# A change to a kernel

A Trainium2 kernel in raw Bass. Each change is traced through the code before it is run; then its result is given, and at the end why.

## The inputs

From the reference program:

~~~python
D_MODEL = 1024
BATCH = 1
SEQ = 256
DEPTH = 2
CHUNK = 64
Q_BLOCK = 128
EPS = 1e-6
N_MOD = 6
MLA_HEADS = 8
MLA_NOPE = 64
MLA_ROPE = 32
MLA_V = 64
Q_LORA = 256
KV_LORA = 128
ROPE_BASE = 10000.0
SB_HEADS = 8
SB_HEAD_DIM = 64
MLA_WIDTH = MLA_HEADS * MLA_V
SB_WIDTH = SB_HEADS * SB_HEAD_DIM
MIX_WIDTH = MLA_WIDTH + SB_WIDTH
IN_COLS = Q_LORA + KV_LORA + MLA_ROPE + 3 * SB_WIDTH
SPLIT_POINTS = (Q_LORA, Q_LORA + KV_LORA, Q_LORA + KV_LORA + MLA_ROPE,
                Q_LORA + KV_LORA + MLA_ROPE + SB_WIDTH,
                Q_LORA + KV_LORA + MLA_ROPE + 2 * SB_WIDTH)
D_FF = 2560
N_EXPERTS = 8
TOP_K = 2
D_FF_EXPERT = 3584
N_DENSE = (DEPTH + 1) // 2
N_MOE = DEPTH // 2
kernel_name = 'hymba_mla_stickbreaking_moe_adaln_chunk_causal'
_drawn_inputs = setup_inputs
def setup_inputs(seed: int = 0) -> dict:
    key = jax.random.key(seed)
    ks = jax.random.split(key, 24)
    f32 = jnp.float32
    def nrm(k, shape, scale):
        return jax.random.normal(k, shape, f32) * scale
    def gain(k, shape):
        return 1.0 + 0.1 * jax.random.normal(k, shape, f32)
    offset = jax.random.randint(ks[2], (BATCH, 1), 0, 64) * CHUNK
    positions = (offset + jnp.arange(SEQ, dtype=jnp.int32)[None, :]).astype(jnp.int32)
    return {
        'x': nrm(ks[0], (BATCH, SEQ, D_MODEL), 1.0),
        'c': nrm(ks[1], (BATCH, D_MODEL), 1.0),
        'positions': positions,
        'w_ada': nrm(ks[3], (DEPTH, D_MODEL, N_MOD * D_MODEL), 0.5 * D_MODEL ** -0.5),
        'b_ada': nrm(ks[4], (DEPTH, N_MOD * D_MODEL), 0.02),
        'g_mix': gain(ks[5], (DEPTH, D_MODEL)),
        'g_ffn': gain(ks[6], (DEPTH, D_MODEL)),
        'w_in': nrm(ks[7], (DEPTH, D_MODEL, IN_COLS), D_MODEL ** -0.5),
        'g_q_lat': gain(ks[8], (DEPTH, Q_LORA)),
        'w_uq': nrm(ks[9], (DEPTH, Q_LORA, MLA_HEADS * (MLA_NOPE + MLA_ROPE)), Q_LORA ** -0.5),
        'g_kv_lat': gain(ks[10], (DEPTH, KV_LORA)),
        'w_ukv': nrm(ks[11], (DEPTH, KV_LORA, MLA_HEADS * (MLA_NOPE + MLA_V)), KV_LORA ** -0.5),
        'g_grp_mla': gain(ks[12], (DEPTH, MLA_WIDTH)),
        'g_grp_sb': gain(ks[13], (DEPTH, SB_WIDTH)),
        'w_out': nrm(ks[14], (DEPTH, MIX_WIDTH, D_MODEL), MIX_WIDTH ** -0.5),
        'w_ff_gate': nrm(ks[15], (N_DENSE, D_MODEL, D_FF), D_MODEL ** -0.5),
        'w_ff_up': nrm(ks[16], (N_DENSE, D_MODEL, D_FF), D_MODEL ** -0.5),
        'w_ff_down': nrm(ks[17], (N_DENSE, D_FF, D_MODEL), D_FF ** -0.5),
        'w_router': nrm(ks[18], (N_MOE, D_MODEL, N_EXPERTS), D_MODEL ** -0.5),
        'b_router': nrm(ks[19], (N_MOE, N_EXPERTS), 0.01),
        'w_ex_gate': nrm(ks[20], (N_MOE, N_EXPERTS, D_MODEL, D_FF_EXPERT), D_MODEL ** -0.5),
        'w_ex_up': nrm(ks[21], (N_MOE, N_EXPERTS, D_MODEL, D_FF_EXPERT), D_MODEL ** -0.5),
        'w_ex_down': nrm(ks[22], (N_MOE, N_EXPERTS, D_FF_EXPERT, D_MODEL), D_FF_EXPERT ** -0.5),
        'g_final': gain(ks[23], (D_MODEL,)),
    }
def setup_inputs(seed=0):
    import zlib
    import numpy as np
    out = dict(_drawn_inputs(seed))
    spreads = {}
    factors = {'g_q_lat': 3.918, 'b_router': 7.861}
    for name, (base, spread) in spreads.items():
        noise = np.random.default_rng([zlib.crc32(name.encode()), seed]).standard_normal(out[name].shape)
        drawn = base * np.exp(spread * noise) if base else spread * noise
        out[name] = __import__('jax').numpy.asarray(drawn.astype(out[name].dtype))
    for name, factor in factors.items():
        out[name] = (out[name] * factor).astype(out[name].dtype)
    return out
~~~

## The kernel

This version passes the check below. Parts that the changes do not touch are left out, as marked.

~~~python
from contextlib import ExitStack
from itertools import islice
import numpy as np
import concourse.bass as bass
from concourse import mybir
ALU = mybir.AluOpType
ACT = mybir.ActivationFunctionType
AX = mybir.AxisListType
F32 = mybir.dt.float32
F32R = mybir.dt.float32r
I32 = mybir.dt.int32
U32 = mybir.dt.uint32
P = 128
EPS = 1e-6
CHUNK = 64
MASKED = -1e30
ROPE_BASE = 10000.0
EXP_LN = "natural_log_exp_and_others"
ABSENT = 4096.0
RAW = 7
SPLIT = 3
UNIT = 2048
TURN = (6.28125, float(np.float32(0.0019350051879882812)), float(2 * np.pi - 6.28125 - 0.0019350051879882812))
ROUND = 12582912.0
PI_IN = 3.1415925
def trunk_kernel(nc, x_in, c_in, positions, w_ada, b_ada, g_mix, g_ffn, w_in, g_q_lat, w_uq, g_kv_lat,
                 w_ukv, g_grp_mla, g_grp_sb, w_out, w_ff_gate, w_ff_up, w_ff_down, w_router, b_router,
                 w_ex_gate, w_ex_up, w_ex_down, g_final, out):
    L, D, _ = w_ada.shape
    T = x_in.shape[1]
    G = T // P
    KD = D // P
    QL, KVL = g_q_lat.shape[1], g_kv_lat.shape[1]
    MW, SW = g_grp_mla.shape[1], g_grp_sb.shape[1]
    HD = 64
    H = SW // HD
    QW = w_uq.shape[2] // H
    RO = QW - HD
    RH = RO // 2
    LAT = QL + KVL + RO
    FF = w_ff_gate.shape[2]
    E, FE = w_ex_gate.shape[1], w_ex_gate.shape[3]
    FC, EC = FF // 512, FE // 512
    assert (L, G, KD, H, E) == (2, 2, 8, 8, 8) and MW == H * HD and KVL == P and QL == 2 * P
    stream = []
    ends = {}
    def end(name, use):
        ends[name] = sum(s[3] == use for s in stream)
    def k_rows(w, half, c0, n):
        return w[half * 512:(half + 1) * 512, c0:c0 + n].rearrange("(k p) n -> p k n", p=P)
    def add_ada(l, c, half):
        stream.append((k_rows(w_ada[l], half, c * 512, 512), 4, 512, "dve"))
    def add_cols(name, w, c0, n):
        for half in range(2):
            stream.append((k_rows(w, half, c0, n), 4, n, "split"))
        end(name, "split")
    def add_ff(kind, c, half):
        if kind == "down":
            r0 = c * 512 + half * 256
            stream.append((w_ff_down[0][r0:r0 + 256, :].rearrange("(k p) n -> p k n", p=P), 2, 1024, "split"))
        else:
            w = w_ff_gate if kind == "gate" else w_ff_up
            stream.append((k_rows(w[0], half, c * 512, 512), 4, 512, "split"))
        if half == 1:
            end((kind, c), "split")
    def ffn_order(chunks):
        o = []
        for c in range(chunks):
            o += [("gate", c, 0), ("gate", c, 1), ("up", c, 0), ("up", c, 1)]
            if c > 0:
                o += [("down", c - 1, 0), ("down", c - 1, 1)]
        return o + [("down", chunks - 1, 0), ("down", chunks - 1, 1)]
    order = ffn_order(EC)
    ff_order = ffn_order(FC)
    chunks = [(0, c) for c in range(12)] + [(1, c) for c in (0, 1, 2, 3, 6, 7, 8, 9, 4, 5, 10, 11)]
    IN_FF = range(10, 20)
    ada_units = [(l, c, half) for l, c in chunks for half in range(2)]
    FF_FIRST = 3
    ff_ada = {j: 1 for j in range(FF_FIRST, len(ff_order) - 1) if j % 4}
    ff_ada[FF_FIRST] = 2
    for u in ada_units[:8]:
        add_ada(*u)
    for l in range(L):
        ada = iter(ada_units[8:2 * IN_FF.start] if l == 0 else ada_units[2 * IN_FF.stop:])
        def add_next_ada(n):
            for u in islice(ada, n):
                add_ada(*u)
        def add_half(w, c0, n, half):
            stream.append((k_rows(w, half, c0, n), 4, n, "split"))
        add_cols(("lat", l), w_in[l], 0, LAT)
        add_cols(("v", l), w_in[l], LAT + 2 * SW, SW)
        add_next_ada(1)
        for half in range(2):
            add_half(w_in[l], LAT, SW, half)
            add_next_ada(1)
        end(("q", l), "split")
        stream.append((w_uq[l].rearrange("(k p) n -> p k n", p=P), 2, H * QW, "pe"))
        end(("uq", l), "pe")
        add_half(w_in[l], LAT + SW, SW, 0)
        add_next_ada(1)
        stream.append((w_ukv[l].rearrange("(k p) n -> p k n", p=P), 1, 2 * MW, "pe"))
        end(("ukv", l), "pe")
        add_half(w_in[l], LAT + SW, SW, 1)
        end(("k", l), "split")
        add_next_ada(1 if l == 0 else 0)
        for c in range(2):
            for half in range(2):
                add_half(w_out[l], c * 512, 512, half)
                if (c, half) == (0, 0) and l == 0:
                    add_next_ada(1)
                if (c, half) == (1, 0):
# ... lines 112 to 114 left out
        if l == 0:
            n_ff = len(stream)
            done = 2 * IN_FF.start
            for j, u in enumerate(ff_order):
                add_ff(*u)
                for _ in range(ff_ada.get(j, 0)):
                    add_ada(*ada_units[done])
                    done += 1
            assert done == 2 * IN_FF.stop
            n_second = len(stream)
    N0 = len(stream)
    split_at = {}
    counts = {"split": 0, "pe": 0, "dve": 0}
    for n, s in enumerate(stream):
        split_at[n] = counts[s[3]]
        counts[s[3]] += 1
    units_of = {use: [n for n, s in enumerate(stream) if s[3] == use] for use in counts}
    S0 = counts["split"]
    NU = len(order)
    at = {u: j for j, u in enumerate(order)}
    def sb_heads(i):
        return [i, i + 2, i + 4, i + 6] if i < 2 else [4 * ((i - 2) // 2) + (i - 2) % 2 + a for a in (0, 2)]
    assert NU % RAW == 0 and NU % SPLIT == 0
    with ExitStack() as ctx:
        def sb(name, shape, dt=F32, where=None):
            return (where or ctx).enter_context(nc.sbuf_tensor(name, shape, dt))
        def sem(name):
            return ctx.enter_context(nc.semaphore(name))
        bank = [ctx.enter_context(nc.psum_tensor(f"bank{i}", [P, 512], F32)) for i in range(8)]
# ... lines 144 to 153 left out
        early.close()
        h_hi = sb("h_hi", [P, KD, T], F32R)
        h_lo = sb("h_lo", [P, KD, T], F32R)
        ident = sb("ident", [P, P])
        ones = sb("ones", [P, P])
        from_here = sb("from_here", [P, P])
        before = sb("before", [P, P])
# ... lines 161 to 164 left out
        cols2 = sb("cols2", [P, 32])
# ... lines 166 to 255 left out
        vec_used = sem("vec_used"); crossed = sem("crossed"); mod_done = sem("mod_done"); gate_done = sem("gate_done")
# ... lines 257 to 281 left out
        ONE_LAYER = 3
        block = ctx.enter_context(nc.Block())
        def unit_view(n):
            _, k, cols, _ = stream[n]
            return raw[:, n % RAW, 0:k * cols].rearrange("p (k n) -> p k n", k=k)
        def unit_wait(eng, n):
            eng.wait_ge(unit_in[n % RAW], 16 * (n // RAW + 1))
        @block.sync
        def _(sp):
            def load(n):
                if n >= RAW:
                    old = n - RAW
                    sp.wait_ge({"split": lo_done, "pe": plain_used, "dve": vec_used}[stream[old][3]], split_at[old] + 1)
                sp.dma_start(unit_view(n), stream[n][0]).then_inc(unit_in[n % RAW], 16)
            r1 = b_ada.rearrange("l (r p) -> (l r) p", p=P)
            nb = L * 6 * KD
# ... lines 298 to 338 left out
            sp.dma_start(br[:, :], b_router[0:1, :].to_broadcast([P, E])).then_inc(router_in, 16)
            sp.wait_ge(plain_used, counts["pe"])
            sp.wait_ge(vec_used, counts["dve"])
            sp.wait_ge(lo_done, S0)
            with sp.Fori(0, E) as q:
# ... lines 344 to 354 left out
        def _(pool):
            n = 0
            for t in (ident, from_here, before, chunked, strict, ones, slot_no):
                if t is slot_no:
                    pool.iota(t[:, :], pattern=[[1, P]], base=0, channel_multiplier=0,
                              allow_small_or_imprecise_dtypes=True).then_inc(pool_own, 1)
                else:
                    pool.memset(t[:, :], 1.0 if t in (ones, from_here, before) else 0.0).then_inc(pool_own, 1)
# ... lines 363 to 380 left out
        def _(act_e):
            own = [0]
            def link(ins):
                ins.then_inc(act_own, 1)
                own[0] += 1
                act_e.wait_ge(act_own, own[0])
            def hi(s):
                n = units_of["split"][s]
                words = stream[n][1] * stream[n][2]
                unit_wait(act_e, n)
                if s >= SPLIT:
                    act_e.wait_ge(split_used, s - SPLIT + 1)
                act_e.activation(w_hi[:, s % SPLIT, 0:words], raw[:, n % RAW, 0:words], ACT.Copy).then_inc(hi_done, 1)
            def rstd_of(m, n):
                act_e.wait_ge(var_done, m + 1)
                link(act_e.activation(rstd[:, 0:n], squares[:, 0:n], ACT.Ln))
                act_e.activation(rstd[:, 0:n], rstd[:, 0:n], ACT.Exp, scale=-0.5).then_inc(rstd_done, 1)
            def evacuate(m, dst, gain, shift):
                for k in range(KD):
                    if k % 2 == 0:
                        act_e.wait_ge(h_tp, 4 * m + k // 2 + 1)
                    src = bank[k // 2][:, (k % 2) * T:(k % 2 + 1) * T]
                    if shift is None:
                        act_e.activation(dst[:, k, :], src, ACT.Copy, scale=gain(k)).then_inc(hf_done, 1)
                    else:
                        act_e.activation(dst[:, k, :], src, ACT.Identity, bias=shift(k), scale=gain(k)).then_inc(hf_done, 1)
# ... lines 407 to 409 left out
            for l in range(L):
# ... lines 411 to 437 left out
                def out_of_psum(i):
                    act_e.wait_ge(split_used, ends["q" if i < 2 else "k", l])
                    dst = (q_sbt if i < 2 else k_sbt)[:, 2 * (i % 2):2 * (i % 2) + 2, :]
                    act_e.activation(dst, bank[4 + i][:, :].rearrange("p (a t) -> p a t", t=T), ACT.Copy,
                                     scale=HD ** -0.5 if i < 2 else 1.0).then_inc(qk_done, 1)
# ... lines 443 to 459 left out
                for b in range(3):
                    col = 8 + 2 * l + b if b < 2 else 12 + l
                    src = bank[0][:, b * T:(b + 1) * T] if b < 2 else bank[1][:, 0:T]
                    act_e.activation(lat_t[:, b, :], src, ACT.Copy, scale=cols2[:, col:col + 1]).then_inc(latt_done, 1)
                out_of_psum(0)
                out_of_psum(1)
                act_e.wait_ge(plain_used, ends["uq", l])
                for g in range(G):
                    bq = 2 if g == 0 else 0
# ... lines 469 to 472 left out
                hi(s); s += 1
                act_e.wait_ge(plain_used, ends["ukv", l])
                for i in range(2):
                    kv = bank[2 + i][:, :].rearrange("p (h c) -> p h c", c=P)
# ... lines 477 to 544 left out
            def evacuate_rows(done):
                for i in range(2):
                    act_e.activation(ye_hi[:, i * 512:(i + 1) * 512], bank[4 + i][:, :], ACT.Copy).then_inc(done, 1)
            def evacuate_gathered(q, half):
                act_e.wait_ge(hg_ready, q * 2 + (half + 1))
                for k in range(4 * half, 4 * half + 4):
                    act_e.activation(hgf[:, k, :], bank[6 + k // 4][:, (k % 4) * P:(k % 4 + 1) * P], ACT.Identity,
                                     bias=mod[:, 1, 1, 0, k:k + 1], scale=mod[:, 1, 1, 1, k:k + 1]).then_inc(hgf_done, 1)
            def evacuate_selection(q):
                act_e.wait_ge(sw_tp, q + 1)
                act_e.activation(sel_t[:, :], bank[3][:, 0:T], ACT.Copy).then_inc(sw_done, 1)
            def expert(q):
                def hi_e(j):
                    act_e.wait_ge(unit_in[(N0 + j) % RAW], q * (16 * NU // RAW) + 16 * ((N0 + j) // RAW + 1))
                    act_e.wait_ge(split_used, q * NU + (S0 + j - SPLIT + 1))
                    act_e.activation(w_hi[:, (S0 + j) % SPLIT, :], raw[:, (N0 + j) % RAW, :], ACT.Copy).then_inc(hi_done, 1)
                def silu(c):
                    act_e.wait_ge(split_used, q * NU + (S0 + at["gate", c, 1] + 1))
                    act_e.activation(e_act[:, :], bank[0][:, :], ACT.Silu).then_inc(esilu, 1)
                def high_t(c):
                    act_e.wait_ge(e_tp, q * EC + (c + 1))
                    act_e.activation(e_hi[:, c % 2, :, :], bank[2][:, :].rearrange("p (k t) -> p k t", t=P),
                                     ACT.Copy).then_inc(ehi_done, 1)
# ... lines 568 to 600 left out
        def _(dve):
            own = [0]
            def link(ins):
                ins.then_inc(dve_own, 1)
                own[0] += 1
                dve.wait_ge(dve_own, own[0])
            def lo(s):
                n = units_of["split"][s]
                words = stream[n][1] * stream[n][2]
                dve.wait_ge(hi_done, s + 1)
                dve.tensor_tensor(w_lo[:, s % SPLIT, 0:words], raw[:, n % RAW, 0:words],
                                  w_hi[:, s % SPLIT, 0:words].bitcast(F32), ALU.subtract).then_inc(lo_done, 1)
            nsq = [0]
            def variance(cols):
                nsq[0] += cols[-1][1]
                dve.wait_ge(sq_done, nsq[0])
                for i, (a, b, w) in enumerate(cols):
                    ins = dve.tensor_scalar(squares[:, a:b], squares[:, a:b], 1.0 / w, EPS, ALU.mult, ALU.add)
                    if i + 1 < len(cols):
                        link(ins)
                ins.then_inc(var_done, 1)
            def split_operand(m, src):
                for j in range(4):
                    dve.wait_ge(hf_done, 8 * m + 2 * j + 2)
                    part = slice(2 * j, 2 * j + 2)
                    dve.tensor_copy(h_hi[:, part, :], src[:, part, :]).then_inc(h_done, 1)
                    dve.wait_ge(h_done, 8 * m + 2 * j + 1)
                    dve.tensor_tensor(h_lo[:, part, :], src[:, part, :], h_hi[:, part, :].bitcast(F32),
                                      ALU.subtract).then_inc(h_done, 1)
            def normalise(norm):
                dve.wait_ge(rstd_done, norm + 1)
                for g in range(G):
                    dve.tensor_scalar(y[:, g, :], x[:, g, :], rstd[:, g:g + 1], None, ALU.mult).then_inc(y_done, 1)
            def mod_shift(l, i, b, c0):
                p0 = l * 48 + 24 * i
                dve.tensor_tensor(mod[:, l, i, 0, :], bank[b][:, c0:c0 + KD], cols1[:, p0:p0 + KD], ALU.add).then_inc(mod_done, 1)
            def mod_gain(l, i, b, c0):
                p0 = l * 48 + 24 * i + KD
                gcol = 96 + 16 * i + 8 * l
                link(dve.tensor_tensor(modt[:, i, :], bank[b][:, c0:c0 + KD], cols1[:, p0:p0 + KD], ALU.add))
                dve.scalar_tensor_tensor(out=mod[:, l, i, 1, :], in0=modt[:, i, :], scalar=1.0,
                                         in1=cols1[:, gcol:gcol + KD], op0=ALU.add, op1=ALU.mult).then_inc(mod_done, 1)
            def gate_half(b, r, gate, half, bias, biases):
                dve.wait_ge(crossed, r + 1)
                dve.wait_ge(bias_in, 16 * biases)
                c = slice(half * 512, (half + 1) * 512)
                dve.tensor_tensor(gate[:, c], bias, bank[b][:, :], ALU.add).then_inc(gate_done, 1)
            vec = [0]
            def sum_unit():
                n = units_of["dve"][vec[0]]
                r, half = vec[0] // 2, vec[0] % 2
                vec[0] += 1
                w = unit_view(n)
                unit_wait(dve, n)
                if r not in IN_FF:
                    dst = ring_sum[:, r % 2, :]
                    if r >= 2 and half == 0:
                        dve.wait_ge(crossed, r - 1)
                else:
                    dst = ff_sum[:, r - IN_FF.start, :]
                for k in range(4):
                    ck = cols2[:, 4 * half + k:4 * half + k + 1]
                    if half == 0 and k == 0:
                        ins = dve.tensor_scalar(dst, w[:, k, :], ck, None, ALU.mult)
                    else:
                        ins = dve.scalar_tensor_tensor(out=dst, in0=w[:, k, :], scalar=ck, in1=dst, op0=ALU.mult, op1=ALU.add)
                    if k < 3:
                        link(ins)
                ins.then_inc(vec_used, 1)
                if half == 0:
                    dve.wait_ge(vec_used, vec[0])
            def add_gated(gate, used, ready, product, halves=(0, 1)):
                for c in halves:
                    for g in range(G):
                        i = 2 * c + g
                        if i in ready:
                            dve.wait_ge(quarter_done, ready[i])
                        else:
                            dve.wait_ge(split_used, used[c])
                        cs = slice(c * 512, (c + 1) * 512)
                        link(dve.tensor_tensor(product(i % 2), bank[4 + i][:, :], gate[:, cs], ALU.mult))
                        dve.tensor_tensor(x[:, g, cs], x[:, g, cs], product(i % 2), ALU.add).then_inc(x_done, 1)
# ... lines 683 to 696 left out
                                                      op0=ALU.mult, op1=ALU.add))
                link(dve.tensor_scalar(rest[:, 1, :, :], rest[:, 1, :, :], float(np.pi / 2), None, ALU.add))
                dve.tensor_scalar(rest[:, :, :, :], rest[:, :, :, :], PI_IN, -PI_IN, ALU.min, ALU.max).then_inc(angles, 1)
                dve.wait_ge(trig_done, 1)
                for i in range(2):
                    half = slice(i * RH, (i + 1) * RH)
                    dve.tensor_copy(cos2[:, :, 0, half], trig[:, 1, :, :]).then_inc(trig2, 1)
                    dve.tensor_scalar(sin2[:, :, 0, half], trig[:, 0, :, :], -1.0 if i == 0 else 1.0, None, ALU.mult).then_inc(trig2, 1)
            dve.wait_ge(cols_tp, 1)
            dve.tensor_copy(cols1[:, :], bank[0][:, 0:P]).then_inc(cols_done, 1)
            dve.tensor_copy(cols2[:, 0:30], bank[0][:, P:P + 30]).then_inc(cols_done, 1)
            dve.wait_ge(cols_done, 2)
            for _ in range(4):
                sum_unit()
            variance([(0, 2, D)])
            normalise(0)
            for _ in range(4):
                sum_unit()
            s = 0
            for l in range(L):
                m = ONE_LAYER * l
                RM = 4 if l == 0 else IN_FF.stop
                if l == 0:
                    dve.wait_ge(crossed, 4)
                    mod_shift(0, 0, 4, 0)
                    mod_gain(0, 0, 4, KD)
                    lo(s); s += 1
                    split_operand(m, hf)
                    lo(s); s += 1
                    lo(s); s += 1
                    rotation_angles()
                else:
                    variance([(0, 2, D)])
                    normalise(4 * l)
                    dve.wait_ge(crossed, IN_FF.stop)
                    for i in range(2):
                        mod_shift(1, i, 2, 2 * KD * i)
                        mod_gain(1, i, 2, 2 * KD * i + KD)
                    split_operand(m, hf)
                    lo(s); s += 1
                for _ in range(2):
                    lo(s); s += 1
                    sum_unit()
                variance([(0, 2, QL), (2, 4, KVL)])
                dve.wait_ge(rstd_done, 4 * l + 2)
                if l == 0:
                    dve.wait_ge(trig2, 4)
# ... lines 744 to 747 left out
                lo(s); s += 1
                sum_unit()
                for g in range(G):
                    kr = lat[:, g, QL + KVL:LAT]
# ... lines 752 to 760 left out
                lo(s); s += 1
                sum_unit()
                gate_half(6, RM, gate_m, 0, gate_m[:, 0:512], 2 + l)
                gate_half(7, RM + 1, gate_m, 1, gate_m[:, 512:1024], 2 + l)
                lo(s); s += 1
                if l == 0:
                    sum_unit()
                dve.wait_ge(qtok_done, 4 * (l + 1))
                for g in range(G):
# ... lines 770 to 779 left out
                if l == 0:
                    sum_unit()
                dve.wait_ge(plain_used, ends["ukv", l])
                for i in range(2):
                    kv = bank[i][:, :].rearrange("p (h c) -> p h c", c=P)
# ... lines 785 to 792 left out
                for i in range(6 + 2):
# ... lines 794 to 806 left out
                    if i < 6:
# ... lines 808 to 820 left out
                        heads = 4 if i < 2 else 2
                        w = 512 // heads
                        c0 = 4 * i if i < 2 else H + 2 * (i - 2)
                        pr = probs[:, i % 2, :].rearrange("p (h k) -> p h k", k=w)
                        mk = chunked[:, T - w:T].rearrange("p (o k) -> p o k", o=1).to_broadcast([P, heads, w])
                        link(dve.tensor_tensor(pr, bank[4][:, :].rearrange("p (h k) -> p h k", k=w), mk, ALU.add))
                        dve.tensor_reduce(neg_max[:, c0:c0 + heads], pr, AX.X, ALU.max, negate=True).then_inc(max_done, 1)
                    if i == 3:
                        lo(s); s += 1
                    if i < 2 and l == 0:
                        sum_unit()
                    if i == 3 and l == 0:
                        dve.wait_ge(crossed, 8)
                        mod_shift(0, 1, 7, 0)
                    if 1 <= i <= 6:
                        j = i - 1
                        t = 6 * l + j
                        dve.wait_ge(p_tp, t + 1)
                        if j >= 2:
                            dve.wait_ge(mpv_done, t - 1)
                        dve.tensor_copy(probs_t[:, j % 2, :], bank[5][:, :]).then_inc(pt_done, 1)
                dve.wait_ge(p_done, 16 * (l + 1))
                link(dve.reciprocal(recip[:, :], sums[:, :]))
                dve.wait_ge(mpv_done, 6 * (l + 1))
                for g in range(G):
# ... lines 846 to 857 left out
                        dve.tensor_scalar(part, part, rstd[:, 2 * g + i:2 * g + i + 1], None, ALU.mult).then_inc(y_done, 1)
                split_operand(m + 1, hf)
                sum_unit()
                sum_unit()
                lo(s); s += 1
                sum_unit()
                sum_unit()
                dve.wait_ge(gate_done, 2 if l == 0 else 6)
                for c in range(2):
                    add_gated(gate_m, (ends["out", l, 0], ends["out", l, 1]), {0: 5 * l + 1, 2: 5 * l + 2},
                              lambda i: probs[:, i, :], (c,))
                    if (l, c) == (0, 0):
                        dve.wait_ge(crossed, 10)
                        mod_gain(0, 1, 0, 0)
                if l == 1:
                    for half in range(2):
                        gate_half(half, RM + 2 + half, gate_f, half, gate_f[:, half * 512:(half + 1) * 512], 4)
                variance([(0, 2, D)])
                normalise(4 * l + 3)
                if l == 0:
                    lo(s); s += 1
                    split_operand(m + 2, hfn)
                    lo(s); s += 1
                    lo(s); s += 1
                    def gated_ff(c):
                        dve.wait_ge(silu_done, 2 * c + 2)
                        dve.wait_ge(split_used, ends["up", c])
                        for i in range(2):
                            link(dve.tensor_tensor(act[:, 2 * i:2 * i + 2, :], act[:, 2 * i:2 * i + 2, :],
                                                   bank[2 + i][:, :].rearrange("p (k t) -> p k t", t=T), ALU.mult))
                        if c >= 2:
                            dve.wait_ge(split_used, ends["down", c - 2])
                        dve.tensor_copy(a_hi[:, c % 2, :, :], act[:, :, :]).then_inc(a_done, 1)
                        dve.wait_ge(a_done, 2 * c + 1)
                        dve.tensor_tensor(a_lo[:, c % 2, :, :], act[:, :, :], a_hi[:, c % 2, :, :].bitcast(F32),
                                          ALU.subtract).then_inc(a_done, 1)
                    for j, (kind, c, half) in enumerate(ff_order):
                        if j >= FF_FIRST:
                            lo(s); s += 1
                        for _ in range(ff_ada.get(j, 0)):
                            sum_unit()
                        if (kind, c, half) == ("gate", 1, 1):
                            gated_ff(0)
                        if (kind, half) == ("down", 1) and c + 1 < FC:
                            gated_ff(c + 1)
                    for half in range(2):
# ... lines 904 to 949 left out
            def select(slot):
                for g in range(G):
                    dve.tensor_scalar(sel[:, g, :], slot_no[:, :], slot[:, g:g + 1], None, ALU.is_equal).then_inc(sel_done, 1)
            def low_rows(i, done):
                c = slice(i * 512, (i + 1) * 512)
                dve.tensor_tensor(ye_lo[:, c], bank[4 + i][:, :], ye_hi[:, c].bitcast(F32), ALU.subtract).then_inc(done, 1)
            def add_rows(i, done):
                g, half = i // 2, i % 2
                a = acc[:, g, half * 512:(half + 1) * 512]
                dve.scalar_tensor_tensor(out=a, in0=bank[6 + i % 2][:, :], scalar=w_before[:, g:g + 1], in1=a,
                                         op0=ALU.mult, op1=ALU.add).then_inc(done, 1)
            def split_gathered(q):
                for i in range(2):
                    dve.wait_ge(hgf_done, q * KD + (4 * i + 4))
                    part = slice(4 * i, 4 * i + 4)
                    dve.tensor_copy(hg_hi[:, part, :], hgf[:, part, :]).then_inc(hg_done, 1)
                    dve.wait_ge(hg_done, q * 4 + (2 * i + 1))
                    dve.tensor_tensor(hg_lo[:, part, :], hgf[:, part, :], hg_hi[:, part, :].bitcast(F32),
                                      ALU.subtract).then_inc(hg_done, 1)
# ... lines 969 to 980 left out
            def expert(q):
                def lo_e(j):
                    dve.wait_ge(hi_done, q * NU + (S0 + j + 1))
                    sl = (S0 + j) % SPLIT
                    dve.tensor_tensor(w_lo[:, sl, :], raw[:, (N0 + j) % RAW, :], w_hi[:, sl, :].bitcast(F32),
                                      ALU.subtract).then_inc(lo_done, 1)
                def gated(c):
                    dve.wait_ge(esilu, q * EC + (c + 1))
                    dve.wait_ge(split_used, q * NU + (S0 + at["up", c, 1] + 1))
                    dve.tensor_tensor(e_act[:, :], e_act[:, :], bank[1][:, :], ALU.mult).then_inc(ea_done, 1)
                def low_t(c):
                    dve.wait_ge(ehi_done, q * EC + (c + 1))
                    dve.tensor_tensor(e_lo[:, c % 2, :, :], bank[2][:, :].rearrange("p (k t) -> p k t", t=P),
                                      e_hi[:, c % 2, :, :].bitcast(F32), ALU.subtract).then_inc(elo_done, 1)
                for j, (kind, c, half) in enumerate(order):
# ... lines 996 to 1002 left out
                    if (kind, c, half) == ("up", 0, 0):
                        for i in range(4):
                            dve.wait_ge(sc_ready, q * 4 + (i + 1))
                            add_rows(i, acc_done)
                    if (kind, half) == ("up", 1) and c > 0:
                        low_t(c - 1)
                    if (kind, c, half) == ("gate", 1, 1):
                        gated(0)
                    if (kind, c, half) == ("down", 3, 1):
# ... lines 1012 to 1016 left out
                        select(now)
                    if (kind, half) == ("down", 1) and c + 1 < EC:
                        gated(c + 1)
                    if (kind, c, half) == ("down", EC - 1, 0):
# ... lines 1021 to 1054 left out
        def _(pe):
            mm = pe.matmul
            def product(o, lh, ll, rh, rl, first, last):
                mm(o, lh, rh, start=first, stop=False, skip_group_check=True)
                mm(o, lh, rl, start=False, stop=False, skip_group_check=True)
                return mm(o, ll, rh, start=False, stop=last, skip_group_check=True)
            plain = [0]
            def plain_unit():
                n = units_of["pe"][plain[0]]
                plain[0] += 1
                unit_wait(pe, n)
                return unit_view(n)
            def across(r, b, c0=None):
                pe.wait_ge(vec_used, 2 * r + 2)
                src = ff_sum[:, r - IN_FF.start, :] if r in IN_FF else ring_sum[:, r % 2, :]
                if c0 is None:
                    last = mm(bank[b][:, :], ones[:, :], src, start=True, stop=True)
                else:
                    for j in range(4):
                        last = mm(bank[b][:, c0 + j:c0 + j + 1], src[:, j * P:(j + 1) * P], ones[:, 0:1], start=True,
                                  stop=True, skip_group_check=True)
                last.then_inc(crossed, 1)
            s = [0]
            def split_unit():
                n = units_of["split"][s[0]]
                _, k, cols, _ = stream[n]
                sl = s[0] % SPLIT
                s[0] += 1
                pe.wait_ge(lo_done, s[0])
                f = lambda w: w[:, sl, 0:k * cols].rearrange("p (k n) -> p k n", k=k)
                return f(w_hi), f(w_lo)
            def transposes(m, ready):
                pe.wait_ge(y_done, ready)
                for j in range(4):
                    for a in range(2):
                        for g in range(G):
                            k = 2 * j + a
                            last = pe.transpose(bank[j][:, a * T + g * P:a * T + (g + 1) * P], y[:, g, k * P:(k + 1) * P],
                                                ident[:, :])
                    last.then_inc(h_tp, 1)
            def operand_slices(m, kk):
                if m is not None and kk % 2 == 0:
                    pe.wait_ge(h_done, 8 * m + kk + 2)
            def rows_product(banks, cols, m=None, by_group=False):
                for half in range(2):
                    wh, wl = split_unit()
                    for g in range(G):
                        for k in range(4):
                            kk = 4 * half + k
                            if g == 0:
                                operand_slices(m, kk)
                            last = product(bank[banks + g][:, 0:cols], h_hi[:, kk, g * P:(g + 1) * P],
                                           h_lo[:, kk, g * P:(g + 1) * P], wh[:, k, :], wl[:, k, :], kk == 0, kk == 7)
                        if by_group and (half, g) == (1, 0):
                            last.then_inc(quarter_done, 1)
                    last.then_inc(split_used, 1)
            def columns_half(b0, half, m=None):
                wh, wl = split_unit()
                for j in range(4):
                    for k in range(4):
                        kk = 4 * half + k
                        if j == 0:
                            operand_slices(m, kk)
                        o = bank[b0 + j // 2][:, (j % 2) * T:(j % 2 + 1) * T]
                        js = slice(j * P, (j + 1) * P)
                        last = product(o, wh[:, k, js], wl[:, k, js], h_hi[:, kk, :], h_lo[:, kk, :],
                                       kk == 0 and j % 2 == 0, kk == 7)
                last.then_inc(split_used, 1)
            def columns_product(b0, m=None):
                columns_half(b0, 0, m)
                columns_half(b0, 1, m)
            pe.wait_ge(consts, 5)
            pe.wait_ge(c_silu, 1)
            pe.wait_ge(small_in, 16 * 8)
            pe.transpose(bank[0][:, 0:P], rows1[:, :], ident[:, :])
            pe.transpose(bank[0][:, P:P + 30], rows2[0:30, :], ident[0:30, 0:30]).then_inc(cols_tp, 1)
            pe.wait_ge(cols_done, 2)
            across(0, 4, 0)
            across(1, 4, 4)
            transposes(0, 2)
            across(2, 4, 8)
            across(3, 4, 12)
            normed = 0
            for l in range(L):
                m = ONE_LAYER * l
                RM = 4 if l == 0 else IN_FF.stop
                normed += 2
                if l > 0:
                    for n in range(8):
                        across(12 + n, 2, 4 * n)
                    pe.wait_ge(mod_done, 8)
                    transposes(m, normed)
                rows_product(0, LAT, m)
                rows_product(2, 512)
                columns_half(4, 0)
                across(RM, 6)
                pe.wait_ge(latn_done, 4 * (l + 1))
                pe.wait_ge(lat_done, 2 * (l + 1))
# ... lines 1153 to 1158 left out
                columns_half(4, 1)
                uq = plain_unit()
                pe.wait_ge(latt_done, 3 * (l + 1))
                pe.wait_ge(vsb_done, 2 * (l + 1))
                for g in range(G):
                    bq = 2 if g == 0 else 0
                    for i, (a, w) in enumerate(((0, 5 * QW), (5 * QW, 3 * QW))):
                        for k in range(2):
                            last = mm(bank[bq + i][:, 0:w], lat_t[:, k, g * P:(g + 1) * P], uq[:, k, a:a + w],
                                      start=k == 0, stop=k == 1)
                last.then_inc(plain_used, 1)
                across(RM + 1, 7)
                pe.wait_ge(gate_done, 2 if l == 0 else 6)
                columns_half(6, 0)
                ukv = plain_unit()
                pe.wait_ge(qtok_done, 4 * (l + 1))
                for g in range(G):
                    bk = 2 if g == 0 else 0
                    for i in range(2):
                        last = mm(bank[bk + i][:, :], lat_t[:, 2, g * P:(g + 1) * P], ukv[:, 0, i * 512:(i + 1) * 512],
                                  start=True, stop=True)
                last.then_inc(plain_used, 1)
                columns_half(6, 1)
                for i in range(8):
# ... lines 1183 to 1199 left out
                if l == 0:
                    across(6, 7, 0)
                for i in range(6 + 3):
                    t = 6 * l + i
                    if i < 6:
                        if i >= 1:
                            pe.wait_ge(zm_done, t)
                        for a, h in enumerate(sb_heads(i)):
                            pp = slice((h % 2) * HD, (h % 2 + 1) * HD)
                            kb, qs, w = (1, slice(P, T), P) if i < 2 else (0, slice(0, T), T)
                            last = mm(bank[0][:, a * w:(a + 1) * w], k_sbt[pp, h // 2, kb * P:(kb + 1) * P],
                                      q_sbt[pp, h // 2, qs], start=(a == 0), stop=True, skip_group_check=True)
                        last.then_inc(z_ready, 1)
# ... lines 1213 to 1318 left out
            pe.wait_ge(router_in, 32)
            pe.wait_ge(hf_done, KD * L * ONE_LAYER)
            for k in range(KD):
                last = mm(bank[4][0:E, 0:T], wr[:, k, :], hfm[:, k, :], start=k == 0, stop=k == KD - 1)
# ... lines 1323 to 1332 left out
            mm(o(2), ones[:, :], chosen[:, 0, :], start=False, stop=False, skip_group_check=True)
            mm(o(2), ones[:, :], chosen[:, 1, :], start=False, stop=True, skip_group_check=True).then_inc(pos_ready, 1)
            def gather(q):
                pe.wait_ge(sel_done, q * 2 + 2)
                for k in range(KD):
                    for g in range(G):
                        last = mm(bank[6 + k // 4][:, (k % 4) * P:(k % 4 + 1) * P], y[:, g, k * P:(k + 1) * P], sel[:, g, :],
                                  start=(k % 4 == 0 and g == 0), stop=g == 1, skip_group_check=True)
                    if k % 4 == 3:
                        last.then_inc(hg_ready, 1)
            def selection_t(q):
                for g in range(G):
                    last = pe.transpose(bank[3][:, g * P:(g + 1) * P], sel[:, g, :], ident[:, :])
                last.then_inc(sw_tp, 1)
            def scatter(i, done):
                g, half = i // 2, i % 2
                for part in (ye_hi, ye_lo):
                    last = mm(bank[6 + i % 2][:, :], sel_t[:, g * P:(g + 1) * P], part[:, half * 512:(half + 1) * 512],
                              start=part is ye_hi, stop=part is ye_lo, skip_group_check=True)
                last.then_inc(done, 1)
            gather(0)
            def expert(q):
                def unit(kind, c, half):
                    j = at[(kind, c, half)]
                    pe.wait_ge(lo_done, q * NU + (S0 + j + 1))
                    sl = (S0 + j) % SPLIT
                    k = 2 if kind == "down" else 4
                    f = lambda w: w[:, sl, :].rearrange("p (k n) -> p k n", k=k)
                    return f(w_hi), f(w_lo)
                def into(kind, c, b):
                    for half in range(2):
                        wh, wl = unit(kind, c, half)
                        if (kind, c) == ("gate", 0):
                            pe.wait_ge(hg_done, q * 4 + (2 * half + 2))
                        for k in range(4):
                            kk = 4 * half + k
                            last = product(bank[b][:, :], hg_hi[:, kk, :], hg_lo[:, kk, :], wh[:, k, :], wl[:, k, :],
                                           kk == 0, kk == 7)
                        last.then_inc(split_used, 1)
                def act_t(c):
                    pe.wait_ge(ea_done, q * EC + (c + 1))
                    if c > 0:
                        pe.wait_ge(elo_done, q * EC + c)
                    for a in range(4):
                        last = pe.transpose(bank[2][:, a * P:(a + 1) * P], e_act[:, a * P:(a + 1) * P], ident[:, :])
                    last.then_inc(e_tp, 1)
                def down(c, pair):
                    pe.wait_ge(elo_done, q * EC + (c + 1))
                    wh, wl = unit("down", c, pair)
                    for half in range(2):
                        for k in range(2):
                            kk = 2 * pair + k
                            cs = slice(half * 512, (half + 1) * 512)
                            last = product(bank[4 + half][:, :], e_hi[:, c % 2, kk, :], e_lo[:, c % 2, kk, :],
                                           wh[:, k, cs], wl[:, k, cs], c == 0 and kk == 0, c == EC - 1 and kk == 3)
                    last.then_inc(split_used, 1)
# ... lines 1389 to 1428 left out
_INS = ["x", "c", "positions", "w_ada", "b_ada", "g_mix", "g_ffn", "w_in", "g_q_lat", "w_uq", "g_kv_lat", "w_ukv",
        "g_grp_mla", "g_grp_sb", "w_out", "w_ff_gate", "w_ff_up", "w_ff_down", "w_router", "b_router", "w_ex_gate",
        "w_ex_up", "w_ex_down", "g_final"]
def kernel(**inputs):
# ... lines 1433 to 1436 left out
    for name in _INS:
        a = np.ascontiguousarray(inputs[name])
        arrays[f"in_{name}"] = a
        args.append(nc.dram_tensor(f"in_{name}", a.shape, mybir.dt.from_np(a.dtype), kind="ExternalInput").ap())
    shape = inputs["x"].shape
    out = nc.dram_tensor("out_trunk", shape, F32, kind="ExternalOutput").ap()
# ... lines 1443 to 1446 left out
~~~

## The check

Each version is built for the chip and then run in the instruction-level simulator with its race detector on. The run must end, and the outputs must be finite and agree with the reference within bounds. A version can fail by a data race, a semaphore race, a deadlock, NaN or inf, wrong values, a read of memory that it has not written, or a refusal by the build. The simulator fills memory that was never written with NaN and refuses most reads of bytes that still belong to an earlier tile.

## Change 1, to the kernel above

~~~diff
--- before.py
+++ after.py
@@ -48,8 +48,8 @@
         ends[name] = sum(s[3] == use for s in stream)
     def k_rows(w, half, c0, n):
         return w[half * 512:(half + 1) * 512, c0:c0 + n].rearrange("(k p) n -> p k n", p=P)
-    def add_ada(l, c, half):
-        stream.append((k_rows(w_ada[l], half, c * 512, 512), 4, 512, "dve"))
+    def add_ada(l, c, half, use="dve"):
+        stream.append((k_rows(w_ada[l], half, c * 512, 512), 4, 512, use))
     def add_cols(name, w, c0, n):
         for half in range(2):
             stream.append((k_rows(w, half, c0, n), 4, n, "split"))
@@ -78,8 +78,9 @@
     FF_FIRST = 3
     ff_ada = {j: 1 for j in range(FF_FIRST, len(ff_order) - 1) if j % 4}
     ff_ada[FF_FIRST] = 2
-    for u in ada_units[:8]:
-        add_ada(*u)
+    FIRST = 4
+    for u in ada_units[:2 * FIRST]:
+        add_ada(*u, use="pe")
     for l in range(L):
         ada = iter(ada_units[8:2 * IN_FF.start] if l == 0 else ada_units[2 * IN_FF.stop:])
         def add_next_ada(n):
@@ -641,21 +642,21 @@
                 dve.scalar_tensor_tensor(out=mod[:, l, i, 1, :], in0=modt[:, i, :], scalar=1.0,
                                          in1=cols1[:, gcol:gcol + KD], op0=ALU.add, op1=ALU.mult).then_inc(mod_done, 1)
             def gate_half(b, r, gate, half, bias, biases):
-                dve.wait_ge(crossed, r + 1)
+                dve.wait_ge(crossed, r - FIRST + 1)
                 dve.wait_ge(bias_in, 16 * biases)
                 c = slice(half * 512, (half + 1) * 512)
                 dve.tensor_tensor(gate[:, c], bias, bank[b][:, :], ALU.add).then_inc(gate_done, 1)
             vec = [0]
             def sum_unit():
                 n = units_of["dve"][vec[0]]
-                r, half = vec[0] // 2, vec[0] % 2
+                r, half = vec[0] // 2 + FIRST, vec[0] % 2
                 vec[0] += 1
                 w = unit_view(n)
                 unit_wait(dve, n)
                 if r not in IN_FF:
                     dst = ring_sum[:, r % 2, :]
-                    if r >= 2 and half == 0:
-                        dve.wait_ge(crossed, r - 1)
+                    if r >= FIRST + 2 and half == 0:
+                        dve.wait_ge(crossed, r - FIRST - 1)
                 else:
                     dst = ff_sum[:, r - IN_FF.start, :]
                 for k in range(4):
@@ -706,18 +707,14 @@
             dve.tensor_copy(cols1[:, :], bank[0][:, 0:P]).then_inc(cols_done, 1)
             dve.tensor_copy(cols2[:, 0:30], bank[0][:, P:P + 30]).then_inc(cols_done, 1)
             dve.wait_ge(cols_done, 2)
-            for _ in range(4):
-                sum_unit()
             variance([(0, 2, D)])
             normalise(0)
-            for _ in range(4):
-                sum_unit()
             s = 0
             for l in range(L):
                 m = ONE_LAYER * l
                 RM = 4 if l == 0 else IN_FF.stop
                 if l == 0:
-                    dve.wait_ge(crossed, 4)
+                    dve.wait_ge(plain_used, 2 * FIRST)
                     mod_shift(0, 0, 4, 0)
                     mod_gain(0, 0, 4, KD)
                     lo(s); s += 1
@@ -728,7 +725,7 @@
                 else:
                     variance([(0, 2, D)])
                     normalise(4 * l)
-                    dve.wait_ge(crossed, IN_FF.stop)
+                    dve.wait_ge(crossed, IN_FF.stop - FIRST)
                     for i in range(2):
                         mod_shift(1, i, 2, 2 * KD * i)
                         mod_gain(1, i, 2, 2 * KD * i + KD)
@@ -830,7 +827,7 @@
                     if i < 2 and l == 0:
                         sum_unit()
                     if i == 3 and l == 0:
-                        dve.wait_ge(crossed, 8)
+                        dve.wait_ge(crossed, 8 - FIRST)
                         mod_shift(0, 1, 7, 0)
                     if 1 <= i <= 6:
                         j = i - 1
@@ -867,7 +864,7 @@
                     add_gated(gate_m, (ends["out", l, 0], ends["out", l, 1]), {0: 5 * l + 1, 2: 5 * l + 2},
                               lambda i: probs[:, i, :], (c,))
                     if (l, c) == (0, 0):
-                        dve.wait_ge(crossed, 10)
+                        dve.wait_ge(crossed, 10 - FIRST)
                         mod_gain(0, 1, 0, 0)
                 if l == 1:
                     for half in range(2):
@@ -1065,7 +1062,7 @@
                 unit_wait(pe, n)
                 return unit_view(n)
             def across(r, b, c0=None):
-                pe.wait_ge(vec_used, 2 * r + 2)
+                pe.wait_ge(vec_used, 2 * (r - FIRST) + 2)
                 src = ff_sum[:, r - IN_FF.start, :] if r in IN_FF else ring_sum[:, r % 2, :]
                 if c0 is None:
                     last = mm(bank[b][:, :], ones[:, :], src, start=True, stop=True)
@@ -1129,11 +1126,20 @@
             pe.transpose(bank[0][:, 0:P], rows1[:, :], ident[:, :])
             pe.transpose(bank[0][:, P:P + 30], rows2[0:30, :], ident[0:30, 0:30]).then_inc(cols_tp, 1)
             pe.wait_ge(cols_done, 2)
-            across(0, 4, 0)
-            across(1, 4, 4)
+            def ada_columns(r):
+                for half in range(2):
+                    w = plain_unit()
+                    for j in range(4):
+                        for k in range(4):
+                            kk = 4 * half + k
+                            last = mm(bank[4][:, 4 * r + j:4 * r + j + 1], w[:, k, j * P:(j + 1) * P],
+                                      cols2[:, kk:kk + 1], start=(r, kk, j) == (0, 0, 0), stop=kk == KD - 1,
+                                      skip_group_check=True)
+                    last.then_inc(plain_used, 1)
+            for r in range(FIRST - 1):
+                ada_columns(r)
             transposes(0, 2)
-            across(2, 4, 8)
-            across(3, 4, 12)
+            ada_columns(FIRST - 1)
             normed = 0
             for l in range(L):
                 m = ONE_LAYER * l
~~~

### Trace

1. Hunks in order.
   - `add_ada` gains `use`, the stream tag.
   - `FIRST = 4`: stream units 0..7 are tagged "pe" instead of "dve".
   - `gate_half`: its `crossed` threshold drops by 4.
   - `sum_unit`: `r` starts at 4; the `ring_sum` reuse wait is rebased.
   - DVE start: eight `sum_unit()` calls go; `wait_ge(crossed, 4)` becomes `wait_ge(plain_used, 8)`.
   - DVE layer 1: the `crossed` wait becomes 16.
   - DVE layer 0: `crossed` 8 becomes 4, and 10 becomes 6.
   - `across`: its `vec_used` wait is rebased by 8.
   - PE start: four `across` calls become `ada_columns(0..3)`, reading `raw` and `cols2`, writing bank 4 columns 0..15, incrementing `plain_used`.

2. Stream bookkeeping. `split_at`, `counts` and `units_of` are computed from the tags, and `end(name, use)` counts tags at the time it is called. `units_of["pe"]` now begins 0..7, followed by uq and ukv. `ends["uq", 0]` was 1 and becomes 9; `ends["ukv", 0]` becomes 10. PE increments `plain_used` once per half in `ada_columns`, 8 in all, then once after the uq products (9) and once after ukv (10). The counts agree. The final waits use `counts["pe"]` and `counts["dve"]`, which move too.

3. Ring of raw slots, RAW = 7. Units 0..6 need no wait. `load(7)` has old = 0, tag "pe", and waits `plain_used >= 1`; `load(8)` waits for 2; `load(14)` has old = 7 and waits for 8. `load(15)` has old = 8, which is the first split unit. PE runs `unit_wait(pe, n)`: unit 0 wants `unit_in[0] >= 16`, unit 7 wants `unit_in[0] >= 32`. The refill of slot 0 is issued after the last matmul of unit 0 increments. The Trainium skill's TensorE page says matmuls start and complete in program order, so that increment covers every read of the unit. No overwrite race appears, and no two loads of one slot are in flight together.

4. Could the new PE order deadlock? PE needs units 0..5 before `transposes(0, 2)`, all within the first seven loads. It then waits `y_done >= 2`, from DVE `normalise(0)`, which needs `rstd_done` from ACT after `variance`. None of those printed steps needs units 6 or 7. After the transposes PE takes units 6 and 7; unit 7 needs only `plain_used >= 1`. DVE then waits for 8, which arrives. The order of small loads on SP is partly left out. Formerly `load(7)` waited for `vec_used >= 1`, and that increment came after `cols_done`, hence after `small_in`. The new first increment also comes after PE's `small_in` and `cols_done` waits. Formerly `vec_used` 5..8 came after `normalise(0)`; now `plain_used` reaches 6 before it and 7, 8 after it. No earlier release is made later than y. No cycle follows.

5. Are the matmul operands legal and right? `w[:, k, j*P:(j+1)*P]` is a [128,128] stationary operand, and `cols2[:, kk:kk+1]` a [128,1] moving operand. `cols2` is F32 by the default of `sb`. `raw` is loaded from F32 weights by an SP DMA; the Trainium skill's DMA page allows casts, a float32r destination included, only from GpSimd, so `raw` is float32. Both sides match. A one-column moving operand was already used with `ones[:, 0:1]`. Output is `bank[4][:, c:c+1]`, F32, 128 partitions.

6. Values. `k_rows` puts row half*512 + k*128 + p on partition p, that is row kk*128 + p. The removed sum used `cols2[:, 4*half+k]`, the same index kk. The product gives sum over p of w[p, j*128+m] * c, on partition m, summed over kk = 0..7. Column 4r+j: r = 0, 1 fill 0..7 for `mod_shift(0, 0, 4, 0)`; r = 2, 3 fill 8..15 for `mod_gain(0, 0, 4, KD)`. That matches the former c0 of 0, 4, 8, 12.

7. Does the single `start` suffice? It is true only at (r, kk, j) = (0, 0, 0). The loop is j outer, k inner. First trip: column 0, kk 0 clears the bits of bank 4 on all quadrants and overwrites. kk 1..3 accumulate. Column 1, kk 0: start false, bit clear, overwrite; then accumulate. Half 1 adds kk 4..7. Middle trip r = 2: columns 8..11 still have clear bits, so kk 0 overwrites. Last, r = 3, column 15, kk 7 stops. By the PSUM page, a matmul without the first flag overwrites where the bit is clear, and the bits belong to columns; the columns here are disjoint. A second start in the bank would have cleared open columns, but none is issued. `transposes(0, 2)` between r = 2 and r = 3 writes banks 0..3 only, so it does not clear bank 4.

8. Bank ownership. DVE reads bank 4 after `plain_used >= 8`, attached to the last matmul. The next PE write to bank 4 is `columns_half(4, 0)`, after `rows_product(0, LAT, m)`, which waits on `h_done`. DVE performs `split_operand` after `mod_shift` and `mod_gain`, and `mod_gain` reads the bank in a linked instruction before continuing. The shift's bank read is ahead of it in the strict FIFO of VectorE, and `split_operand` waits `hf_done`, the scaled evacuation. The ACT wait on `mod_done` is in left-out lines and unaltered. No PSUM collision is visible.

9. `cols2` for PE: DVE writes columns 0..29 and increments `cols_done`; PE waits for 2 before the first `ada_columns`. Bank 0 is likewise released before the transposes.

10. Renumbering. `sum_unit` takes dve unit 0 as r = 4; `across(4)` waits `vec_used >= 2`. `across(5)` waits 4; `across(20)` waits 34, and r = 20 is dve index 32 and 33. `crossed` counts: r = 4 gives 1, so `gate_half(6, 4, ...)` waits 1; r = 20 gives 17. Layer 1 waits 16, i.e. chunks 4..19. The waits 4 and 6 cover chunks up to 7 and 9. All agree.

11. Could `ring_sum` be overwritten early? r = 4 and 5 have no previous writer now, and the condition starts at r = 6: wait `crossed >= 1`, i.e. `across(4)`. r = 7 waits 2, `across(5)`. r = 20 waits 15; its slot was last used by r = 8, crossing 5. Closed.

12. Removed waits on DVE: unit waits for 0..7 disappear along with its reads. Split unit 8 is guarded by `hi_done`, after ACT's `unit_wait`. The former `crossed >= 4` also carried PE's earlier waits and the transposes; `plain_used >= 8` on the same PE queue carries the waits that PE now makes before it, and the transposes too. `h_hi` reuse of early space keeps its ordering.

13. No fault was found. The riskiest access is the bank 4 accumulation interleaved over 16 columns with one start, closed by `start=(r, kk, j) == (0, 0, 0)` and clear per-column bits, and read after `dve.wait_ge(plain_used, 2 * FIRST)`. Left-out lines could hold an unadjusted `crossed` threshold, but nothing printed shows one. The forecast is a pass.

Verdict before the run: it passes the check (chance of passing: 90 in 100).

### Result

The version passed the check. It also gave the right result on a Trainium2 chip.

## Why change 1 passed

A near version failed with a data race:

~~~text
PsumBankConflict: PSUM bank conflict (core 0): DVE READ(bank4) and the earlier PE WRITE(bank4) both use PSUM bank 4, partitions 0-31, and nothing orders them: the earlier instruction is PE instruction #75 and engine DVE is only synchronized with PE instructions through #66.
Prior Instruction I-3884 :  PE Matmult out=[dt.float32@bank4_set+10:[[512, 128], [1, 1]]] in=[dt.float32@cols2_set:[[32, 128], [1, 1]], dt.float32@raw_set+8448:[[14336, 128], [1, 128]]] start_tensor_calc=False stop_tensor_calc=False tile_size=(128, 128) tile_position=(0, 0) 
[cut]
~~~

From that version to this one:

~~~diff
--- before.py
+++ after.py
@@ -715,7 +715,6 @@
                 RM = 4 if l == 0 else IN_FF.stop
                 if l == 0:
-                    dve.wait_ge(plain_used, FIRST)
+                    dve.wait_ge(plain_used, 2 * FIRST)
                     mod_shift(0, 0, 4, 0)
-                    dve.wait_ge(plain_used, 2 * FIRST)
                     mod_gain(0, 0, 4, KD)
                     lo(s); s += 1
~~~

The weak spot is bank 4, which PE now fills in place. `ada_columns(0..3)` writes columns 0..15, and DVE reads 0..7 in `mod_shift(0, 0, 4, 0)` and 8..15 in `mod_gain(0, 0, 4, KD)`. `dve.wait_ge(plain_used, 2 * FIRST)` stands before both reads, so all eight unit increments, hence all sixteen columns, are complete first.

The near version waited only for `plain_used` 4 before `mod_shift`. Its columns 0..7 were finished, but PE could still be writing columns 8..15 of the same bank. The message names that pair by bank and partitions: a DVE read against PE instruction #75, with DVE synchronized through #66. By the code, two transposes and 64 matmuls make 66, and #75 is r = 2, half 0, j = 2, k = 0. That is column 10, as `bank4_set+10` shows, and unit 4, since 8448 = 4 * 2048 + 256.

The deciding rule is in the message and on the PSUM page: two engines may not access one bank and quadrant at once, even at disjoint columns. The accumulation itself holds because the only `start` among these matmuls is at (0, 0, 0), so later columns find clear bits and overwrite. The result was also right on the chip.

The trace in hindsight. The forecast was right. Step 8 decided it, placing the bank 4 read after `plain_used >= 8`; step 7 settled the single `start`.

Step 4 is false in "now `plain_used` reaches 6 before it": PE makes those six increments before its own `y_done` wait, but nothing orders them against DVE's `normalise(0)`; only 7 and 8 are after it. No deadlock follows.

Step 8 rests on left-out ACT lines for the `mod_done` wait, and step 12 on left-out lines for the reuse of early space. Step 13 left open an unadjusted `crossed` threshold in unseen lines; the pass settles that for the simulated run.

To carry over. When partial sums move from SBUF into a PSUM bank that PE fills column by column, check that another engine's first read of any column waits for the last PE write to the whole bank, not just to the columns it reads, or that PE waits for that read before it writes the bank again.
